# A change to a kernel

A Trainium2 kernel in raw Bass. Each change is traced through the code before it is run; then its result is given, and at the end why.

## The inputs

From the reference program:

~~~python
D_MODEL = 1024
BATCH = 1
SEQ = 1024
DEPTH = 1
MEM_LEN = 256
NORM_EPS = 1e-6
MLA_HEADS = 8
MLA_NOPE_DIM = 64
MLA_ROPE_DIM = 32
MLA_QK_DIM = MLA_NOPE_DIM + MLA_ROPE_DIM
MLA_V_DIM = 64
MLA_Q_RANK = 192
MLA_KV_RANK = 128
ROPE_BASE = 10000.0
Q_BLOCK = 128
HG_HEADS = 4
HG_KEY_DIM = 128
HG_VAL_DIM = 128
HG_CHUNK = 64
MLA_WIDTH = MLA_HEADS * MLA_V_DIM
HG_FWIDTH = HG_HEADS * HG_KEY_DIM
HG_WIDTH = HG_HEADS * HG_VAL_DIM
MIX_WIDTH = MLA_WIDTH + HG_WIDTH
IN_SIZES = (MLA_Q_RANK, MLA_KV_RANK, MLA_ROPE_DIM, HG_FWIDTH, HG_FWIDTH, HG_FWIDTH, HG_WIDTH, HG_WIDTH)
IN_WIDTH = sum(IN_SIZES)
X_HEADS = 4
X_HEAD_DIM = D_MODEL // X_HEADS
MOE_GROUPS = 8
MOE_PER_GROUP = 8
MOE_EXPERTS = MOE_GROUPS * MOE_PER_GROUP
MOE_TOP_K = 2
MOE_HIDDEN = 256
MOE_BLOCK = 128
_first_inputs = first_inputs
SSM_GROUP = 16
SSM_WIDTH = D_MODEL // 2
SSM_GROUPS = SSM_WIDTH // SSM_GROUP
SSM_STATE = 64
CONV_WIDTH = D_MODEL
CONV_K = 3
D_FF = 4 * D_MODEL
DT_MIN = 1e-3
DT_MAX = 1e-1
def setup_inputs(seed=0):
    out = dict(first_inputs(seed))
    for name, value in second_inputs(seed + 1).items():
        if name != "x":
            out[name + "_2"] = value
    return out
def setup_inputs(seed=0):
    import zlib
    import numpy as np
    out = dict(_drawn_inputs(seed))
    spreads = {}
    factors = {'norm_ffn': 8.0,
     'moe_w_group': 3.831,
     'moe_b_group': 8.0,
     'moe_w_expert': 4.103,
     'moe_b_expert': 8.0,
     'moe_w_gate': 3.809,
     'moe_w_up': 3.583,
     'moe_w_down': 3.585,
     'norm_mix_g_2': 59.373,
     'b_in_2': 59.419,
     'lam_re_2': 64.0,
     'lam_im_2': 64.0,
     'log_dt_2': 64.0,
     'ssm_b_re_2': 64.0,
     'ssm_b_im_2': 64.0,
     'ssm_c_re_2': 64.0,
     'ssm_c_im_2': 64.0,
     'ssm_d_2': 200.0,
     'w_glu_a_2': 3.276,
     'w_glu_b_2': 23.905,
     'conv_b_2': 200.0,
     'norm_mlp_g_2': 200.0,
     'norm_final_g_2': 22.885}
    for name, (base, spread) in spreads.items():
        noise = np.random.default_rng([zlib.crc32(name.encode()), seed]).standard_normal(out[name].shape)
        drawn = base * np.exp(spread * noise) if base else spread * noise
        out[name] = jnp.asarray(drawn.astype(out[name].dtype))
    for name, factor in factors.items():
        out[name] = (out[name] * factor).astype(out[name].dtype)
    return out
~~~

## The kernel

This version passes the check below. Parts that the changes do not touch are left out, as marked.

~~~python
import math
from contextlib import ExitStack
import numpy as np
import concourse.bass as bass
from concourse import mybir
P = 128
F32 = mybir.dt.float32
F32R = mybir.dt.float32r
BF16 = mybir.dt.bfloat16
I32 = mybir.dt.int32
ALU = mybir.AluOpType
ACT = mybir.ActivationFunctionType
AX = mybir.AxisListType.X
T = 1024
NT = T // P
D = 1024
KD = D // P
EPS = 1e-6
CH = 512
MH, NOPE, ROPE, VD = 8, 64, 32, 64
QK = NOPE + ROPE
QR, KVR = 192, 128
HALF = ROPE // 2
ROPE_BASE = 10000.0
HH, HK = 4, 128
LEVELS = 7
MASKED = 5
MEM = 256
XH, XD = 4, 256
G, PG, E, EH = 8, 8, 64, 256
# ... lines 31 to 45 left out
    def __init__(self, eng, sem, tally):
        self.eng, self.sem, self.tally = eng, sem, tally
# ... lines 48 to 52 left out
    def __init__(self, nc, ctx):
        self.nc, self.ctx, self.n, self.live, self.spent = nc, ctx, 0, [], []
        self.own = {}
        for e in ("vector", "scalar", "gpsimd", "tensor"):
            self.own[e] = (ctx.enter_context(nc.semaphore(f"{e}_step")), [0])
        self.arrived = [ctx.enter_context(nc.semaphore(f"weights{b}_arrived")) for b in range(2)]
        self.arrivals = [0, 0]
    def chain(self, name, eng):
        sem, tally = self.own[name]
        return Chain(eng, sem, tally)
    def sem(self, name):
        self.n += 1
        self.live.append(self.nc.alloc_semaphore(f"{name}_{self.n}"))
        return self.live[-1]
    def hold_sem(self, name):
        return self.ctx.enter_context(self.nc.semaphore(name))
# ... lines 69 to 76 left out
def sbuf(ctx, nc, name, shape, dt=F32):
    return ctx.enter_context(nc.sbuf_tensor(name, shape, dt))
# ... lines 79 to 90 left out
        def _(sp):
            for m in range(NT):
                sp.dma_start(x[:, m], rows[:, m]).then_inc(c.x_in[m], 16)
                if m == 0:
                    sp.dma_start(gain, a["norm_mix"].to_broadcast([P, D])).then_inc(c.gain_in, 16)
# ... lines 96 to 112 left out
    done = c.sem("loaded")
    with nc.Block() as block:
        @block.sync
        def _(sp):
            for dst, src in pairs:
                with nc.allow_non_contiguous_dma("small parameters"):
                    sp.dma_start(dst, src).then_inc(done, 16)
            sp.wait_ge(done, 16 * len(pairs))
def norm_transpose(c, name, src, dst, gain, tiles, keep=None):
# ... lines 122 to 172 left out
                def _(sp):
                    for m in range(tiles):
                        sp.wait_ge(row_ready, m + 1)
                        sp.dma_start(keep[m * P:(m + 1) * P, :], normed[:, m % 2]).then_inc(kept[m % 2], 16)
                    for b in range(2):
                        sp.wait_ge(kept[b], 16 * tiles // 2)
def norm_split(c, name, src, dst, gain, tiles, room=None, loads=(), arrived=None, fetch=None,
               gain_in=None, ahead=None, first=None):
    nc = c.nc
    c.recycle()
    blocks = [(t, m, parts, g) for t, parts, g, n in ([first] if first else []) + [(src, dst, gain, tiles)]
              for m in range(n)]
# ... lines 185 to 202 left out
            def _(sp):
                for i, (t, what) in enumerate(loads):
                    with nc.allow_non_contiguous_dma("small parameters"):
                        sp.dma_start(t, what).then_inc(others_in if i else gain_loaded, 16)
                if fetch:
                    fetch(sp)
                if len(loads) > 1:
                    sp.wait_ge(others_in, 16 * (len(loads) - 1))
# ... lines 211 to 263 left out
    def __init__(self, w, rows, src, evacuate, engine, tokens=None, then=None, finish=None, after=0,
                 ready=None):
        self.w, self.rows, self.evacuate, self.engine, self.then = w, rows, evacuate, engine, then
        self.src, self.nk, self.finish, self.after, self.ready = src, w.shape[1], finish, after, ready
        self.tokens = tokens or (lambda b: slice(b * P, (b + 1) * P))
class Stream:
    def __init__(self, c, ctx, name, kp=2, cuts=2):
        self.c, self.kp, self.cuts, self.started = c, kp, cuts, 0
        self.raw = sbuf(ctx, c.nc, f"{name}_raw", [P, 2, kp, CH])
        self.cut = sbuf(ctx, c.nc, f"{name}_cut", [P, cuts, 2, kp, CH])
# ... lines 274 to 278 left out
        for s, (_, _, w) in enumerate(self.pieces(jobs)[:2]):
            self.load(sp, s, w)
        self.started = 2
def project(c, name, stream, jobs, banks=8, source=None, side=None, following=None, fetch=None):
# ... lines 283 to 285 left out
    n, started, before = len(pieces), stream.started, list(c.arrivals)
# ... lines 287 to 289 left out
    with ExitStack() as ctx:
# ... lines 291 to 294 left out
        emptied = {e: c.sem(f"{name}_{e}_emptied") for e in ("scalar", "vector")}
# ... lines 296 to 321 left out
        def serve(eng, make, mine):
# ... lines 323 to 328 left out
            for s, (i, k, _) in enumerate(pieces):
# ... lines 330 to 340 left out
                if last and job.finish and mine == "vector":
                    for b in range(banks):
                        eng.wait_ge(emptied["scalar"], banks * order[i] + b + 1)
# ... lines 344 to 346 left out
        with nc.Block() as block:
# ... lines 348 to 366 left out
            def _(pool):
                c.clear()
                if side:
                    side.gpsimd(pool)
            @block.tensor
            def _(pe):
                for s, (i, first, _) in enumerate(pieces):
# ... lines 374 to 381 left out
                    for b in range(banks):
                        if i and first == 0:
                            pe.wait_ge(emptied[jobs[i - 1].engine], banks * order[i - 1] + b + 1)
# ... lines 385 to 403 left out
            def _(act):
                serve(act, make_high, "scalar")
            @block.vector
            def _(dve):
                serve(dve, make_low, "vector")
def columns(w, i, width=CH):
    return w.rearrange("(k p) n -> p k n", p=P)[:, :, i * width:(i + 1) * width]
def turn_split(c, name, items, parts):
    nc = c.nc
    c.recycle()
    with ExitStack() as ctx:
        ps = psum(ctx, nc, f"{name}_ps", 8)
        turned, high_ready, emptied = [c.sem(f"{name}_{x}") for x in ("turned", "high_ready", "emptied")]
        sums = lambda n: ps[:, n % 8].rearrange("p (k t) -> p k t", t=P)
        with nc.Block() as block:
            @block.tensor
            def _(pe):
                for n, tiles in enumerate(items):
                    if n >= 8:
                        pe.wait_ge(emptied, n - 7)
                    for q, a in enumerate(tiles):
                        ins = nc.tensor.transpose(ps[:, n % 8, q * P:(q + 1) * P], a, c.ident[:])
                    ins.then_inc(turned, 1)
            @block.scalar
            def _(act):
                for n in range(len(items)):
                    act.wait_ge(turned, n + 1)
                    nc.scalar.activation(parts(n)[0].bitcast(F32R), sums(n), ACT.Copy).then_inc(high_ready, 1)
            @block.vector
            def _(dve):
                for n in range(len(items)):
                    dve.wait_ge(high_ready, n + 1)
                    high, low = parts(n)
                    nc.vector.tensor_tensor(low.bitcast(F32R), sums(n), high, ALU.subtract).then_inc(emptied, 1)
def turn(c, name, items, evacuate):
    nc = c.nc
    c.recycle()
    with ExitStack() as ctx:
# ... lines 442 to 444 left out
        def run(eng, copy, parity):
            for n in range(parity, len(items), 2):
                eng.wait_ge(turned, n + 1)
                evacuate(n, ps[:, n % 8], copy).then_inc(out[parity], 1)
        with nc.Block() as block:
            @block.tensor
            def _(pe):
                for n, parts in enumerate(items):
                    if n >= 8:
                        pe.wait_ge(out[n % 2], n // 2 - 3)
                    for q, a in enumerate(parts):
                        rows, cols = a.shape[0], a.shape[-1]
                        ins = nc.tensor.transpose(ps[:cols, n % 8, q * P:q * P + rows], a, c.ident[:rows, :rows])
                    ins.then_inc(turned, 1)
            @block.scalar
            def _(act):
                run(act, lambda o, i: nc.scalar.activation(o, i, ACT.Copy), 0)
            @block.vector
            def _(dve):
                run(dve, lambda o, i: nc.vector.tensor_copy(o, i), 1)
def attention(c, name, heads, keys, qT, kT, v, out, scale, width):
# ... lines 466 to 471 left out
    with ExitStack() as ctx:
# ... lines 473 to 478 left out
        bias = sbuf(ctx, nc, f"{name}_bias", [P, n])
# ... lines 480 to 492 left out
        with nc.Block() as block:
            @block.tensor
            def _(pe):
# ... lines 496 to 515 left out
                def mix(i):
                    h, m = divmod(i, NT)
                    for done in copied:
                        pe.wait_ge(done, i + 1)
# ... lines 520 to 555 left out
            def _(act):
                def exps(i):
# ... lines 558 to 560 left out
                    nc.scalar.activation(probs[:, i % 2].rearrange("p (s k) -> p s k", k=sb_),
                                         ps_s[i % 2][:, :, :sb_], ACT.Exp, bias=bias[:, i:i + 1],
                                         scale=scale, accum_out=total[:, i:i + 1]).then_inc(probs_ready, 1)
# ... lines 564 to 568 left out
def head_pairs(c, name, qT, kT, v, room, mixT, rq):
# ... lines 570 to 577 left out
    with ExitStack() as ctx:
# ... lines 579 to 583 left out
        top, bias, total, inv = [sbuf(ctx, nc, f"{name}_{x}", [P, n]) for x in ("top", "bias", "total", "inv")]
# ... lines 585 to 678 left out
def group_norm(c, name, x, sq, ssq, width, gain):
# ... lines 680 to 683 left out
    with nc.Block() as block:
        @block.vector
        def _(dve):
            do = c.chain("vector", dve)
            do(nc.vector.tensor_tensor(sq, x, x, ALU.mult))
            nc.vector.tensor_reduce(ssq, sq, AX, ALU.add).then_inc(meaned, 1)
            dve.wait_ge(rooted, 1)
            do(nc.vector.reciprocal(ssq, ssq))
            do(nc.vector.tensor_tensor(x, x, ssq.unsqueeze(2).to_broadcast([P, g, width]), ALU.mult))
            if gain is not None:
                do(nc.vector.tensor_tensor(x, x, gain.to_broadcast([P, g, width]), ALU.mult))
        @block.scalar
        def _(act):
            act.wait_ge(meaned, 1)
            nc.scalar.activation(ssq, ssq, ACT.Sqrt, bias=c.eps[:, 0:1], scale=1.0 / width).then_inc(rooted, 1)
def wide_norm(c, name, x, junk, ssq, width, gain, store=None):
# ... lines 700 to 703 left out
    with nc.Block() as block:
        @block.scalar
        def _(act):
            do = c.chain("scalar", act)
            for m in range(tiles):
                for g in range(groups):
                    n = m * groups + g
                    do(nc.scalar.activation(junk, x[:, m, g], ACT.Square, accum_out=ssq[:, n:n + 1]))
            nc.scalar.activation(ssq, ssq, ACT.Sqrt, bias=c.eps[:, 0:1], scale=1.0 / width).then_inc(rooted, 1)
        @block.vector
        def _(dve):
            do = c.chain("vector", dve)
# ... lines 716 to 725 left out
            def _(sp):
                out, stored = store
                for m in range(tiles):
                    sp.wait_ge(scaled, m + 1)
                    sp.dma_start(out[:, m], x[:, m, 0]).then_inc(stored, 16)
                sp.wait_ge(stored, 16 * tiles)
def reduce_angle(nc, do, ang, tmp):
    do(nc.vector.tensor_scalar(tmp, ang, 1.0 / TWO_PI, ROUND, ALU.mult, ALU.add))
    do(nc.vector.tensor_scalar(tmp, tmp, -ROUND, None, ALU.add))
# ... lines 735 to 773 stand in the diff
    STEPS = LEVELS + 4
    with ExitStack() as ctx:
        s = lambda n, shape: sbuf(ctx, nc, f"hg_{n}", shape)
# ... lines 777 to 785 stand in the diff
            "merged", "turned", "copied", "update", "stepped", "summed", "evacuated")]
        wide = lambda a, which: ps[:, 4 * a + 2 * which:4 * a + 2 * which + 2, :].rearrange(
            "p b (c t) -> p (b c) t", t=P)
        def operand(t, l, chunk=None):
            w = 2 << l
            blocks, first = (T // w, 0) if chunk is None else (P // w, chunk * P)
            return view(t, first, [[w, blocks], [t.ap[1][0] + w // 2, 2], [1, w // 2]])
        def decays(a, h, l):
            if l % 2:
                return whole[:, a, :, :T >> l]
            return keep[:, :, h, :T >> l]
# ... lines 797 to 805 left out
                    if 0 <= r < 2:
                        step(a, r, 2 * r + a, i)
        with nc.Block() as block:
            @block.sync
# ... lines 810 to 823 stand in the diff
                            act.wait_ge(keys_grown[a], LEVELS * r + i)
                        act.wait_ge(product[a], (LEVELS + 1) * r + i + 1)
                        w = 2 << i
                        nc.scalar.activation(mine[:, a].rearrange("p (n two w) -> p n two w", two=2, w=w // 2),
                                             operand(key[:, :, h], i), ACT.Copy).then_inc(gathered[a], 1)
# ... lines 829 to 842 left out
                        act.wait_ge(summed[a], r + 1)
                        nc.scalar.activation(out[:, :, h * HK:(h + 1) * HK], wide(a, 0),
                                             ACT.Copy).then_inc(evacuated[a], 1)
                over_steps(step)
# ... lines 847 to 853 stand in the diff
                    for d in range(2):
                        nc.vector.tensor_tensor(queries[:, a, 1 - d], q[:, h], keep[:, d, h],
                                                ALU.mult).then_inc(seeded[a], 1)
                def level(a, r, h, l):
                    done = (LEVELS + 1) * r
# ... lines 859 to 863 left out
                    o = operand(key[:, :, h], l)
                    nc.vector.tensor_tensor(o, o, beside(a, h, l, False), ALU.mult).then_inc(keys_grown[a], 1)
                    if l == 0:
                        dve.wait_ge(product[a], done + 1)
                        nc.vector.tensor_tensor(pairT[:, a], wide(a, 0),
                                                c.ident[:].unsqueeze(1).to_broadcast([P, NT, P]),
                                                ALU.mult).then_inc(placed[a], 1)
                        dve.wait_ge(seeded[a], 3 * (r + 1))
                    dve.wait_ge(product[a], done + l + 2)
                    o = operand(queries[:, a], l)
                    nc.vector.tensor_tensor(o, o, beside(a, h, l, True), ALU.mult).then_inc(queries_grown[a], 1)
                    f = decays(a, h, l)
                    pairs = f.rearrange("p d (n two) -> p d n two", two=2)
# ... lines 877 to 882 stand in the diff
                            wide(a, (l + 1) % 2)).then_inc(placed[a], 1)
                def states(a, r, h):
                    if r + a:
# ... lines 886 to 908 left out
            def _(pe):
                def step(a, r, h, i):
# ... lines 911 to 919 left out
                    elif i <= LEVELS:
# ... lines 921 to 924 left out
                        else:
                            pe.wait_ge(queries_grown[a], LEVELS * r + l)
                            pe.wait_ge(placed[a], (MASKED + 1) * r + min(l, MASKED + 1))
# ... lines 928 to 947 left out
                    else:
                        pe.wait_ge(stepped[a], 2 * NT * (r + 1))
                        for t in range(NT):
                            nc.tensor.matmul(wide(a, 0)[:, t], pairT[:, a, t], values[:, t, hv],
                                             start=True, stop=False)
                            for d in range(2):
                                ins = nc.tensor.matmul(wide(a, 0)[:, t], queries[:, a, 1 - d, t * P:(t + 1) * P],
# ... lines 955 to 957 left out
class Side:
    banks, ps, piece = 0, None, 0
    def turn(self, steps, s, share):
        self.piece = 10 ** 6 if s is None else s
        left = 10 ** 6 if s is None else share
        while left > 0:
            cost = next(steps, None)
            if cost is None:
                break
            left -= cost
# ... lines 968 to 972 left out
        pass
    def sync(self, sp, s):
        pass
# ... lines 976 to 985 stand in the diff
        self.pos = room[:, 6 * half:6 * half + NT]
        self.junk = room[:, 7 * half:7 * half + QR + KVR + ROPE]
# ... lines 988 to 993 stand in the diff
        self.turn(self.dve, s, 2.5)
    def scalar(self, act, s):
        if self.act is None:
            self.act = self.scalar_steps(act)
        self.turn(self.act, s, 1.5)
    def scalar_steps(self, act):
        nc = self.c.nc
        while self.piece < 2 * KD:
            yield None
        act.wait_ge(self.emptied["scalar"], NT)
        do = self.c.chain("scalar", act)
        parts = ((0, QR, self.rstd[:, 0]), (QR, KVR, self.rstd[:, 1]), (QR + KVR, ROPE, self.under))
        for m in range(NT):
            for first, n, ssq in parts:
                ins = nc.scalar.activation(self.junk[:, first:first + n], self.mla_in[:, m, first:first + n], ACT.Square,
# ... lines 1009 to 1015 left out
        for i, n in enumerate((QR, KVR)):
            nc.scalar.activation(self.rstd[:, i], self.rstd[:, i], ACT.Sqrt, bias=self.c.eps[:, 0:1],
                                 scale=1.0 / n).then_inc(self.rooted, 1)
        act.wait_ge(self.angle_ready, 1)
# ... lines 1020 to 1028 stand in the diff
            do(nc.vector.tensor_scalar(self.ang[:, :, j], self.pos, freq, None, ALU.mult))
            yield 0.2
        reduce_angle(nc, do, self.ang, self.t)
        yield 1.2
# ... lines 1033 to 1038 left out
        while self.piece < 2 * KD + 16:
# ... lines 1040 to 1044 left out
        rotary_tables(nc, do, self.tables, self.cos, self.sin, self.kn)
        yield 1.0
        y = [self.mla_in[:, :, QR + KVR + i * HALF:QR + KVR + (i + 1) * HALF] for i in range(2)]
# ... lines 1048 to 1050 left out
        do(nc.vector.tensor_tensor(y[0], a, b, ALU.subtract))
        do(nc.vector.tensor_tensor(y[1], p, q, ALU.add))
        yield 1.5
def rotary_tables(nc, do, tables, cos, sin, gain):
    for t, trig, h in zip(tables, (cos, sin, cos, sin), (0, 1, 1, 0)):
        do(nc.vector.tensor_tensor(t, trig, gain[:, h * HALF:(h + 1) * HALF].unsqueeze(1).to_broadcast(
            [P, NT, HALF]), ALU.mult))
def mla_prepare(c, a, mla_in, side, qn, gains, onorm, values, gate, hT, scratch, qT, kT, v, rq):
# ... lines 1059 to 1078 left out
    with ExitStack() as ctx:
# ... lines 1080 to 1095 left out
        def bank(item, eng=None):
# ... lines 1097 to 1103 left out
        with nc.Block() as block:
            @block.sync
            def _(sp):
                for t, src in ((wqa[:], a["mla_w_q_up"][0, 0:P, :]), (wqb[:], a["mla_w_q_up"][0, P:QR, :]),
                               (wkv[:], a["mla_w_kv_up"][0])):
                    sp.dma_start(t, src).then_inc(w_in, 16)
# ... lines 1110 to 1155 left out
            def _(act):
                def hg_square(m):
                    if m >= 2:
                        act.wait_ge(hg_summed, m - 1)
                    nc.scalar.activation(hg_sq[m % 2], heads(values[:, m]), ACT.Square).then_inc(hg_squared, 1)
                def hg_root(m):
                    act.wait_ge(hg_summed, m + 1)
                    nc.scalar.activation(hg_r[:, m], hg_r[:, m], ACT.Sqrt, bias=c.eps[:, 0:1],
                                         scale=1.0 / HK).then_inc(hg_rooted, 1)
# ... lines 1165 to 1167 left out
                for i in range(NT + 1):
                    if i < NT:
# ... lines 1170 to 1175 left out
                        nc.scalar.activation(two(q[i % 2]), qs, ACT.Copy,
                                             scale=side.rstd[:, 0, i:i + 1]).then_inc(q_copied, 1)
# ... lines 1178 to 1180 left out
                        nc.scalar.activation(k_sq[i % 2], kv[:, :, 0:NOPE], ACT.Square,
                                             scale=side.rstd[:, 1, i:i + 1]).then_inc(k_squared, 1)
                        nc.scalar.activation(v[:, i], kv[:, :, NOPE:], ACT.Copy,
                                             scale=side.rstd[:, 1, i:i + 1]).then_inc(v_taken, 1)
                        act.wait_ge(k_summed, i + 1)
                        nc.scalar.activation(rk[:, i], rk[:, i], ACT.Sqrt, bias=side.under[:, i:i + 1],
                                             scale=1.0 / QK).then_inc(k_rooted, 1)
                        if i >= 2:
                            act.wait_ge(q_summed, i - 1)
                        nc.scalar.activation(two(q_sq[i % 2]), qs, ACT.Square,
                                             scale=side.rstd[:, 0, i:i + 1]).then_inc(q_squared, 1)
                    if i:
                        for j in range(2):
                            ps, sem = bank(("q", i - 1, j), act)
# ... lines 1195 to 1197 left out
                    if i < NT:
                        act.wait_ge(q_summed, i + 1)
                        nc.scalar.activation(rq[:, :, i], rq[:, :, i], ACT.Sqrt, bias=c.eps[:, 0:1],
                                             scale=1.0 / QK).then_inc(q_rooted, 1)
                        if i + 2 < NT:
                            hg_square(i + 2)
                        ps, sem = bank(("hg", i), act)
# ... lines 1205 to 1209 left out
            def _(dve):
                do = c.chain("vector", dve)
                wide = lambda t, n: t.unsqueeze(2).to_broadcast([P, MH, n])
                def take_low(m):
                    ps, sem = bank(("low", m), dve)
# ... lines 1215 to 1235 left out
                for i in range(NT + 1):
# ... lines 1237 to 1253 left out
                    if i:
                        for j in range(2):
                            ps, sem = bank(("k", i - 1, j), dve)
# ... lines 1257 to 1269 left out
            def _(pool):
                do = c.chain("gpsimd", pool)
                def gate_gain(m):
                    g = heads(gate[:, m])
                    nc.gpsimd.tensor_tensor(g, g, onorm.to_broadcast([P, HH, HK]), ALU.mult).then_inc(gated, 1)
# ... lines 1275 to 1277 left out
                for m in range(NT):
# ... lines 1279 to 1282 left out
                    tmp = [rope_room[:, i * MH * HALF:(i + 1) * MH * HALF].rearrange("p (h d) -> p h d", d=HALF)
# ... lines 1284 to 1289 left out
                    nc.gpsimd.tensor_tensor(y[1], tmp[2], tmp[3], ALU.add).then_inc(q_roped, 1)
                    if m + 2 < NT:
                        gate_gain(m + 2)
def mix_first(c, a, x):
    nc = c.nc
    with ExitStack() as ctx:
# ... lines 1296 to 1299 left out
        mla_in = s("mla_in", [P, NT, QR + KVR + ROPE])
# ... lines 1301 to 1305 left out
        lies = lambda n, shape, kb: nc.alloc_sbuf_tensor_at(n, shape, F32, offset=home + 1024 * kb)
        with ExitStack() as hg:
            s = lambda n, shape, dt=F32: sbuf(hg, nc, n, shape, dt)
            key, q = lies("hg_key", [P, 2, HH, T], 0), lies("hg_q", [P, HH, T], 32)
            lbl, lb, lb1 = s("lb_logits", [P, 2, 2, HH]), s("lb", [P, 2, HH]), s("lb1", [P, 2, HH])
            onorm = s("hg_onorm", [P, 1, HK])
            logf = x[:].rearrange("p (d h) t -> p d h t", d=2)
            posi = s("rope_posi", [P, NT, 2 if a["positions"].dtype != I32 else 1], I32)
            cos, sin = s("rope_cos", [P, NT, HALF]), s("rope_sin", [P, NT, HALF])
            qn, kn = s("mla_qn", [P, ROPE]), s("mla_kn", [P, ROPE])
# ... lines 1316 to 1318 left out
            values = s("hg_values", [P, NT, HH * HK])
            gate = s("hg_gate", [P, NT, HH * HK])
# ... lines 1321 to 1337 left out
            jobs += [Job(part(3), True, pair, lambda b, ps: nc.vector.tensor_copy(values[:, b], ps), "vector"),
                     Job(part(4), True, pair, lambda b, ps: nc.scalar.activation(gate[:, b], ps, ACT.Silu), "scalar")]
            with low_:
                stream = Stream(c, low_, "mix_w", kp=1, cuts=3)
                room = values[:].rearrange("p m v -> p (m v)")
                gain = room[:, 3 * D:4 * D]
                make_constants(c, a, x, gain)
                small = [(lbl[:, r, d], a["hg_lb_logits"][r, d].rearrange("(h p) -> p h", p=P))
# ... lines 1346 to 1350 left out
                small += [(posi[:], positions.rearrange("(m p two) -> p m two", p=P, two=posi.shape[-1]))]
                small += [(t[:], a[n][0, NOPE:].unsqueeze(0).to_broadcast([P, ROPE]))
                          for t, n in ((qn, "mla_q_norm"), (kn, "mla_k_norm"))]
# ... lines 1354 to 1357 left out
                small_in = c.hold_sem("hg_parameters_in")
# ... lines 1359 to 1362 left out
                            sp.dma_start(t, what).then_inc(small_in, 16)
                    sp.wait_ge(small_in, 16 * len(small))
                    sp.wait_ge(c.gain_in, 16)
# ... lines 1366 to 1387 stand in the diff
                   x[:].rearrange("p m d -> p (m d)").rearrange("p (j e q) -> p j e q", e=2, q=CH), hT, rq)
        own.close()
        with ExitStack() as w_:
            pair = [sbuf(w_, nc, f"mix_out_{n}", [P, KD, T]) for n in ("high", "low")]
# ... lines 1392 to 1399 left out
def add_jobs(c, src, w, x, back=None):
# ... lines 1401 to 1408 left out
    return [Job(columns(w, i), True, src, add(i), "vector") for i in range(D // CH)]
class MemoryRows:
    TOP = 16 * 1024
    def __init__(self, c, a):
# ... lines 1413 to 1416 left out
        self.gains = nc.alloc_sbuf_tensor_at("x_gains", [P, 2, D], F32, offset=at + 4 * D * MEM // P)
        self.probsT = nc.alloc_sbuf_tensor_at("x_probsT", [P, 2, MEM // P, CH], F32, offset=at)
        self.probs = nc.alloc_sbuf_tensor_at("x_probs", [P, 3, MEM], F32, offset=at + 8 * 1024)
        self.fetched = c.hold_sem("memory_fetched")
    def fetch(self, sp):
        a = self.a
        for t, src in ((self.mem[:], a["mem"][0].rearrange("(m p) d -> p m d", p=P)),
                       (self.gains[:, 0], a["norm_mem"].to_broadcast([P, D])),
                       (self.gains[:, 1], a["norm_cross"].to_broadcast([P, D]))):
            sp.dma_start(t, src).then_inc(self.fetched, 16)
class KeyNorm(Side):
    def __init__(self, c, kv, q, ssq, q_ssq, squares, junk, gain, other):
        self.c, self.kv, self.q, self.ssq, self.q_ssq, self.gain, self.other = c, kv, q, ssq, q_ssq, gain, other
        self.squares, self.junk = squares, junk
        self.dve = self.act = None
        self.summed, self.rooted, self.q_summed = [c.hold_sem(f"x_k_{n}") for n in ("summed", "rooted", "q_summed")]
# ... lines 1433 to 1444 left out
        do = self.c.chain("vector", dve)
# ... lines 1446 to 1458 left out
    def scalar_steps(self, act):
# ... lines 1460 to 1463 left out
        nc.scalar.activation(self.ssq, self.ssq, ACT.Sqrt, bias=self.c.eps[:, 0:1],
                             scale=1.0 / XD).then_inc(self.rooted, 1)
        yield 1.0
        do = self.c.chain("scalar", act)
        for h in range(XH):
            while self.piece < 4 * (h // 2 + 1):
                yield None
            for m in range(NT):
                act.wait_ge(self.emptied["vector"], NT * (h // 2) + m + 1)
# ... lines 1473 to 1478 left out
def memory_attention(c, name, q, kv, kT, qT, gain, q_ssq, out, rows):
# ... lines 1480 to 1486 left out
    items = [("k", m, g) for m in range(nk) for g in range(2)] + [("q", m, g) for g in range(2) for m in range(NT)]
    with ExitStack() as ctx:
# ... lines 1489 to 1491 left out
        top, bias, total, inv = [sbuf(ctx, nc, f"{name}_{x}", [P, n]) for x in ("top", "bias", "total", "inv")]
# ... lines 1493 to 1519 left out
        with nc.Block() as block:
            @block.tensor
            def _(pe):
                for k, (what, m, g) in enumerate(items):
                    if k >= 6:
                        pe.wait_ge(taken_in[k % 2], k // 2 - 2)
                    src = kv if what == "k" else q
# ... lines 1527 to 1530 left out
                def scores(i):
                    h, m = place(i)
                    if i == 0:
                        for e in range(2):
                            pe.wait_ge(taken_in[e], len(items) // 2)
# ... lines 1536 to 1569 left out
            def _(dve):
# ... lines 1571 to 1587 left out
                def store(g):
                    h, half = divmod(g * per, NT)
                    for d in range(2):
                        dve.wait_ge(high_ready, 2 * g + d + 1)
                        at = (slice(None), 2 * h + d, slice(half * P, half * P + CH))
                        nc.vector.tensor_tensor(low[at].bitcast(F32R), ps_o[:, (2 * g + d) % 3], high[at],
                                                ALU.subtract).then_inc(stored, 1)
# ... lines 1595 to 1604 left out
            def _(act):
                nc.scalar.activation(q_ssq, q_ssq, ACT.Sqrt, bias=c.eps[:, 0:1], scale=1.0 / XD).then_inc(rooted, 1)
                take_in(act, 0, lambda o, t: nc.scalar.activation(o, t, ACT.Copy))
                def exps(i):
# ... lines 1609 to 1612 left out
                    nc.scalar.activation(probs[:, i % 3], ps_s[:, i % 3, :MEM], ACT.Exp, bias=bias[:, i:i + 1],
                                         scale=q_ssq[:, h, m:m + 1], accum_out=total[:, i:i + 1]).then_inc(
                                             probs_ready, 1)
                def split(g):
                    h, half = divmod(g * per, NT)
# ... lines 1618 to 1629 left out
def cross_first(c, a, x):
# ... lines 1631 to 1633 left out
    with ExitStack() as ctx:
# ... lines 1635 to 1646 left out
        def job(src, dst, i, w, engine):
            copy = (lambda o, t: nc.scalar.activation(o, t, ACT.Copy)) if engine == "scalar" else (
# ... lines 1649 to 1653 left out
        small_in = c.hold_sem("x_gains_in")
        small = [(t[:], a[w][0].rearrange("(j p) -> p j", p=P)) for t, w in ((gain, "x_q_norm"), (other, "x_k_norm"))]
        room = q[:].rearrange("p m d -> p (m d)")[:, 0:3 * D]
        def fetch(sp):
            stream.begin(sp, kv_jobs)
            with nc.allow_non_contiguous_dma("small parameters"):
                for t, src in small:
                    sp.dma_start(t, src).then_inc(small_in, 16)
# ... lines 1662 to 1676 left out
def router_logits(c, a, x, hT, gain, weights, xn, wr, bias, lg):
    nc = c.nc
    c.recycle(0)
    NE = G + E
# ... lines 1681 to 1686 left out
    with ExitStack() as ctx:
# ... lines 1688 to 1699 left out
        with nc.Block() as block:
            @block.sync
            def _(sp):
                with nc.allow_non_contiguous_dma("small parameters"):
                    for t, src in loads:
                        sp.dma_start(t, src).then_inc(loaded, 16)
                for n in range(2):
                    load_expert_weights(sp, a, weights, n, 2, 2 * n)
                for b in range(BUF):
                    sp.wait_ge(kept[b], 16 * len(range(b, NT, BUF)))
            @block.scalar
            def _(act):
                def root(m):
                    nc.scalar.activation(junk[:], x[:, m], ACT.Square, accum_out=ssq[:, m:m + 1]).then_inc(summed, 1)
                    act.wait_ge(summed, m + 1)
                    nc.scalar.activation(rstd[:, m:m + 1], ssq[:, m:m + 1], ACT.Sqrt, bias=c.eps[:, 0:1],
                                         scale=1.0 / D).then_inc(rooted, 1)
# ... lines 1717 to 1792 left out
        room = s("rt_room", [P, 4 * NT * E])
# ... lines 1794 to 1802 left out
        both, ones, before = s("rt_both", [P, NT, E], BF16), s("rt_ones", [P, P], BF16), s("rt_before", [P, P], BF16)
# ... lines 1804 to 1813 left out
            def _(sp):
                load_expert_weights(sp, a, weights, 2, 2, 4)
# ... lines 1816 to 1827 left out
            def _(act):
                for k, t in enumerate((ex, m2)):
                    act.wait_ge(exps, k + 1)
                    nc.scalar.activation(t[:], t[:], ACT.Exp).then_inc(exps_done, 1)
# ... lines 1832 to 1929 left out
def load_expert_weights(sp, a, weights, w, parts, expert, before=(lambda: None, lambda: None)):
# ... lines 1931 to 1938 left out
        src = a["moe_w_down"][0, bass.ds(expert + h, 1)].rearrange("o (p k) n -> p (o k n)", p=P)
        sp.dma_start(wd[:, w * parts + h].rearrange("p k n -> p (k n)"), src).then_inc(d_in[w], 16)
class ExpertSteps:
    def __init__(self, c, ctx, name, a, xn, y, gain, slot_tok, slot_row, depth, small, parts, slots, weights=None, like=None):
        self.nc, self.c, self.a, self.xn, self.y, self.gain = c.nc, c, a, xn, y, gain
        self.depth, self.small, self.parts, self.slots = depth, small, parts, slots
# ... lines 1945 to 2028 left out
        for half in range(D // CH):
# ... lines 2030 to 2077 left out
def moe_first(c, a, x):
    nc = c.nc
    xn = nc.dram_tensor("ffn_rows", [T, D], F32).ap()
    y = nc.dram_tensor("expert_results", [2 * T, D], F32).ap()
    with ExitStack() as ctx:
# ... lines 2083 to 2088 left out
        with ExitStack() as tmp:
            NE = G + E
# ... lines 2091 to 2103 left out
                def _(sp):
                    def body(n, b, use):
                        if not isinstance(n, int) or n >= 3:
                            st.load_weights(sp, n, b, n * 2)
                    over_blocks(sp, body)
# ... lines 2109 to 2149 left out
                def _(act):
                    st.gate(act, 0, 0)
                    def body(n, b, use):
                        if nxt := ahead(n, b, use, 1):
                            st.gate(act, *nxt[:2])
                        st.take_result(act, n, b, use)
                    over_blocks(act, body)
# ... lines 2157 to 2168 left out
                def _(sp):
                    def body(j):
                        e = sp.value_load(ov_expert[0:1, bass.ds(j, 1)], min_val=0, max_val=E - 1)
                        st.load_weights(sp, j, 0, e)
                    each(sp, body)
                @block.gpsimd
                def _(pool):
                    def body(j):
                        st.gather(pool, j, 0, j + PAIRED)
                        st.scatter(pool, j, 0, j + PAIRED, j)
                        pool.wait_ge(st.scattered[0], 16 * j + 16)
                        pool.sem_inc(blocks_out, 1)
                    each(pool, body)
                @block.tensor
                def _(pe):
                    def body(j):
                        st.turn_rows(pe, j, 0, j)
                        st.up(pe, j, 0, j)
                        st.turn_hidden(pe, j, 0)
                        st.down(pe, j, 0, j)
                    each(pe, body)
                @block.vector
                def _(dve):
                    def body(j):
                        st.take_rowsT(dve, j, 0)
                        st.take_hidden(dve, j, 0)
                        st.take_hiddenT(dve, j, 0)
                    each(dve, body)
                @block.scalar
                def _(act):
                    def body(j):
                        st.gate(act, j, 0)
                        st.take_result(act, j, 0, j)
                    each(act, body)
# ... lines 2203 to 2210 left out
                def _(sp):
                    for m in range(NT):
                        sp.dma_start(got[:, m], src[:, m]).then_inc(arrived[m], 16)
# ... lines 2214 to 2226 left out
    small = [t[:, i * PAIRS:(i + 1) * PAIRS] for i in range(3)]
# ... lines 2228 to 2236 left out
        for dst, src in ((lr, a["lam_re_2"][0, two::2].rearrange("q n -> n q")),
                         (li, a["lam_im_2"][0, two::2].rearrange("q n -> n q")),
                         (dt, a["log_dt_2"][0, two::2].unsqueeze(0).to_broadcast([SN, PAIRS])),
                         (br, a["ssm_b_re_2"][0, two::2].rearrange("q n c -> n q c")),
                         (bi, a["ssm_b_im_2"][0, two::2].rearrange("q n c -> n q c"))):
# ... lines 2242 to 2267 left out
        self.tmp, self.tmp_pool = second[:, 2048:2048 + n], second[:, 4352:4352 + n]
# ... lines 2269 to 2280 left out
        blocks = lambda t, n: t.rearrange("p (g n) -> p g n", n=n)
# ... lines 2282 to 2329 left out
    def __init__(self, c, convolve, source, high, low):
        self.c, self.convolve, self.source, self.high, self.low = c, convolve, source, high, low
        self.high_ready, self.low_ready = c.hold_sem("conv_high_ready"), c.hold_sem("conv_low_ready")
        self.dve = self.act = None
# ... lines 2334 to 2361 left out
    def __init__(self, c, y, z, high, low):
        self.c, self.y, self.z, self.high, self.low = c, y, z, high, low
        self.dve = self.act = self.pe = None
        self.gelu_ready, self.made, self.high_ready = [c.hold_sem(f"z_{n}") for n in ("gelu_ready", "made", "high_ready")]
        self.took = c.hold_sem("z_taken")
# ... lines 2367 to 2427 left out
    def __init__(self, spaces):
        self.x = spaces
        self.dve = self.act = None
# ... lines 2431 to 2444 left out
        nc.scalar.activation(x.rho, x.size, ACT.Exp, scale=float(SJ)).then_inc(x.trig_ready, 1)
# ... lines 2446 to 2451 left out
        do = x.c.chain("vector", dve)
# ... lines 2453 to 2472 left out
        done = 1
# ... lines 2474 to 2507 left out
        do = x.c.chain("gpsimd", pool)
# ... lines 2509 to 2516 left out
    def __init__(self, spaces):
        self.x = spaces
        self.dve = self.act = self.pe = self.sp = None
# ... lines 2520 to 2682 left out
        do = x.c.chain("gpsimd", pool)
# ... lines 2684 to 2689 left out
        do = x.c.chain("vector", dve)
# ... lines 2691 to 2793 left out
        gate = x[:].rearrange("p m d -> p (m d)").rearrange("p (k t) -> p k t", k=KD)
# ... lines 2795 to 2878 left out
                def _(sp):
                    sp.wait_ge(moved, 16)
# ... lines 2881 to 2897 left out
        do = c.chain("scalar", nc.scalar)
# ... lines 2899 to 2934 left out
            def _(sp):
                sp.dma_start(gain[:], a["norm_final_g_2"].unsqueeze(0).to_broadcast([P, D])).then_inc(gain_in, 16)
                for m in range(NT):
                    sp.wait_ge(scaled, m + 1)
                    sp.dma_start(out[:, m], x[:, m]).then_inc(c.stored, 16)
                sp.wait_ge(c.stored, 16 * NT)
            @block.scalar
            def _(act):
                for m in range(NT):
                    nc.scalar.activation(junk[:], x[:, m], ACT.Square, accum_out=ssq[:, m:m + 1]).then_inc(summed, 1)
                    act.wait_ge(summed, m + 1)
                    nc.scalar.activation(rstd[:, m:m + 1], ssq[:, m:m + 1], ACT.Sqrt, bias=c.eps[:, 0:1],
                                         scale=1.0 / D).then_inc(rooted, 1)
            @block.vector
            def _(dve):
                dve.wait_ge(gain_in, 16)
                for m in range(NT):
                    dve.wait_ge(rooted, m + 1)
                    nc.vector.reciprocal(rstd[:, m:m + 1], rstd[:, m:m + 1]).then_inc(inverted, 1)
                    dve.wait_ge(inverted, m + 1)
                    nc.vector.scalar_tensor_tensor(x[:, m], x[:, m], rstd[:, m:m + 1], gain[:],
                                                   ALU.mult, ALU.mult).then_inc(scaled, 1)
# ... lines 2957 to 2963 left out
def program(nc, a, out, stages=("mix", "cross", "moe", "mix2", "mlp", "final")):
    with ExitStack() as ctx:
# ... lines 2966 to 2968 left out
        c.relaid = nc.dram_tensor("s5_laid_out", [P, S5_RAW + 8 * P], F32).ap()
        x, c.x_cut = twins(ctx, nc, "x", "x_cut", [P, NT, D])
        c.ident, c.ones, c.before, c.row = [sbuf(ctx, nc, n, [P, P]) for n in ("ident", "ones", "before", "row")]
# ... lines 2972 to 2978 left out
                def _(sp):
                    sp.dma_start(out[0].rearrange("(m p) d -> p m d", p=P), x[:]).then_inc(c.stored, 16)
                    sp.wait_ge(c.stored, 16)
# ... lines 2982 to 2998 left out
~~~

## The check

Each version is built for the chip and then run in the instruction-level simulator with its race detector on. The run must end, and the outputs must be finite and agree with the reference within bounds. A version can fail by a data race, a semaphore race, a deadlock, NaN or inf, wrong values, a read of memory that it has not written, or a refusal by the build. The simulator fills memory that was never written with NaN and refuses most reads of bytes that still belong to an earlier tile.

## Change 1, to the kernel above

~~~diff
--- before.py
+++ after.py
@@ -735,39 +735,24 @@
     for part in (PI_A, PI_B, PI_C):
         do(nc.vector.scalar_tensor_tensor(ang, tmp, -part, ang, ALU.mult, ALU.add))
     do(nc.vector.tensor_scalar(ang, ang, math.pi, -math.pi, ALU.min, ALU.max))
-def level_masks(c, ctx):
+def level_masks(c, pool, mask, square, done):
     nc = c.nc
-    mask = sbuf(ctx, nc, "mask", [P, MASKED, P])
-    with ExitStack() as tmp:
-        half = sbuf(tmp, nc, "mask_half", [P, MASKED, P])
-        base = sbuf(tmp, nc, "mask_base", [P, MASKED, P])
-        halfT = sbuf(tmp, nc, "mask_halfT", [P, MASKED, P])
-        baseT = sbuf(tmp, nc, "mask_baseT", [P, MASKED, P])
-        with nc.Block() as block:
-            @block.gpsimd
-            def _(pool):
-                for l in range(MASKED):
-                    w = 2 << l
-                    nc.gpsimd.iota(base[:, l], [[w, P // w], [0, w]], base=0, channel_multiplier=0,
-                                   allow_small_or_imprecise_dtypes=True)
-                    nc.gpsimd.iota(half[:, l], [[w // 2, 2 * P // w], [0, w // 2]], base=0,
-                                   channel_multiplier=0, allow_small_or_imprecise_dtypes=True)
-        items = [[src[:, l]] for src in (base, half) for l in range(MASKED)]
-        def out(n, bank, copy):
-            return copy((baseT if n < MASKED else halfT)[:, n % MASKED], bank[:, :P])
-        turn(c, "masks", items, out)
-        with nc.Block() as block:
-            @block.vector
-            def _(dve):
-                do = c.chain("vector", dve)
-                do(nc.vector.tensor_tensor(base[:], base[:], baseT[:], ALU.is_equal))
-                do(nc.vector.tensor_tensor(half[:], half[:], halfT[:], ALU.not_equal))
-                do(nc.vector.tensor_tensor(mask[:], base[:], half[:], ALU.mult))
-    return mask
+    do = c.chain("gpsimd", pool)
+    smaller = c.ident[:]
+    for l in range(MASKED):
+        w = 2 << l
+        now = square[:, l % 2]
+        blocks = lambda t: t.rearrange("p (n w) -> p n w", w=w)
+        do(nc.gpsimd.affine_select(out=blocks(now), in_=blocks(c.ones[:]), compare_op=ALU.is_ge, fill=0.0,
+                                   base=0, pattern=[[-w, P // w], [0, w]], channel_multiplier=1))
+        do(nc.gpsimd.affine_select(out=blocks(now), in_=blocks(now), compare_op=ALU.is_ge, fill=0.0,
+                                   base=w - 1, pattern=[[w, P // w], [0, w]], channel_multiplier=-1))
+        nc.gpsimd.tensor_tensor(mask[:, l], now, smaller, ALU.subtract).then_inc(done, 1)
+        smaller = now
 def view(t, offset, dims):
     a = t[:] if not isinstance(t, bass.AP) else t
     return bass.AP(tensor=a.tensor, offset=a.offset + offset, ap=[list(a.ap[0])] + [list(d) for d in dims])
-def hgrn(c, inputs, q, keep, key, values, lb, lb1, mask, queries, out, lies):
+def hgrn(c, inputs, q, keep, key, values, queries, out, lies):
     nc = c.nc
     c.recycle(0)
     LAG = 5
@@ -777,9 +762,10 @@
         whole, mine = lies("hg_whole", [P, 2, 2, T // 2], 48), lies("hg_mine", [P, 2, T], 56)
         pairT, kdT = lies("hg_pairT", [P, 2, NT, P], 64), lies("hg_kdT", [P, 2, NT, P], 72)
         state = s("state", [P, 2, NT, P])
+        mask, square = s("mask", [P, MASKED, P]), s("square", [P, 2, P])
         ps = psum(ctx, nc, "hg_ps", 8)
         per_slot = lambda n: [c.sem(f"hg_{n}{a}") for a in range(2)]
-        prepared = c.sem("hg_prepared")
+        mask_made = c.sem("hg_mask_made")
         seeded, product, keys_grown, gathered, queries_grown, placed, corners = [per_slot(n) for n in (
             "seeded", "product", "keys_grown", "gathered", "queries_grown", "placed", "corners")]
         merged, turned, copied, update, stepped, summed, evacuated = [per_slot(n) for n in (
@@ -810,14 +796,11 @@
             def _(sp):
                 with nc.allow_non_contiguous_dma("small parameters"):
                     c.relays = s5_relay(sp, inputs, c.relaid, c.relay)
+            @block.gpsimd
+            def _(pool):
+                level_masks(c, pool, mask, square, mask_made)
             @block.scalar
             def _(act):
-                for h in range(HH):
-                    for d in range(2):
-                        nc.scalar.activation(keep[:, d, h], keep[:, d, h], ACT.Identity, bias=lb[:, d, h:h + 1],
-                                             scale=lb1[:, d, h:h + 1]).then_inc(prepared, 1)
-                        nc.scalar.activation(key[:, d, h], key[:, d, h], ACT.Identity,
-                                             scale=lb1[:, d, h:h + 1]).then_inc(prepared, 1)
                 def step(a, r, h, i):
                     if i < LEVELS:
                         if i:
@@ -847,7 +830,6 @@
             @block.vector
             def _(dve):
                 def seed(a, r, h):
-                    dve.wait_ge(prepared, 4 * (h + 1))
                     if r:
                         dve.wait_ge(summed[a], r)
                     nc.vector.tensor_tensor(mine[:, a], key[:, 0, h], key[:, 1, h], ALU.add).then_inc(seeded[a], 1)
@@ -877,6 +859,7 @@
                     nc.vector.tensor_tensor(decays(a, h, l + 1), pairs[:, :, :, 0], pairs[:, :, :, 1],
                                             ALU.mult).then_inc(merged[a], 1)
                     if l < MASKED:
+                        dve.wait_ge(mask_made, l + 1)
                         dve.wait_ge(placed[a], (MASKED + 1) * r + l + 1)
                         nc.vector.copy_predicated(
                             pairT[:, a], mask[:, l].bitcast(I32).unsqueeze(1).to_broadcast([P, NT, P]),
@@ -976,10 +959,12 @@
     def gpsimd(self, pool):
         pass
 class RopeTables(Side):
-    def __init__(self, c, mla_in, posi, cos, sin, kn, small, gains, room):
+    def __init__(self, c, mla_in, posi, cos, sin, kn, small, gains, room, bounds, keep, key):
         self.c, self.mla_in, self.posi, self.cos, self.sin, self.kn = c, mla_in, posi, cos, sin, kn
         self.rstd, self.under = small[:, 0:2], small[:, 2]
         self.gain, self.other = gains
+        self.logits, self.lb, self.lb1 = bounds
+        self.keep, self.key = keep, key
         half = NT * HALF
         take = lambda i: room[:, i * half:(i + 1) * half].rearrange("p (m d) -> p m d", d=HALF)
         self.ang, self.t, self.tables = take(0), take(1), [take(2 + i) for i in range(4)]
@@ -988,6 +973,7 @@
         self.dve = self.act = None
         self.angle_ready, self.trig_ready, self.summed, self.rooted = [
             c.hold_sem(f"rope_{n}") for n in ("angle_ready", "trig_ready", "summed", "rooted")]
+        self.apart, self.bounded = c.hold_sem("bounds_apart"), c.hold_sem("bounds_ready")
     def vector(self, dve, s):
         if self.dve is None:
             self.dve = self.vector_steps(dve)
@@ -1020,9 +1006,27 @@
         nc.scalar.activation(self.sin, self.ang, ACT.Sin).then_inc(self.trig_ready, 1)
         nc.scalar.activation(self.cos, self.t, ACT.Sin).then_inc(self.trig_ready, 1)
         yield 4.0
+        act.wait_ge(self.apart, 1)
+        nc.scalar.activation(self.lb1, self.lb, ACT.Sigmoid, scale=-1.0).then_inc(self.bounded, 1)
+        act.wait_ge(self.bounded, 1)
+        nc.scalar.activation(self.lb, self.lb, ACT.Sigmoid).then_inc(self.bounded, 1)
+        act.wait_ge(self.bounded, 2)
+        yield 1.0
+        for d in range(2):
+            while self.piece < (3 + d) * KD:
+                yield None
+            act.wait_ge(self.emptied["scalar"], (3 + d) * NT)
+            for h in range(HH):
+                nc.scalar.activation(self.keep[:, d, h], self.keep[:, d, h], ACT.Identity,
+                                     bias=self.lb[:, d, h:h + 1], scale=self.lb1[:, d, h:h + 1])
+                yield 1.2
+                nc.scalar.activation(self.key[:, d, h], self.key[:, d, h], ACT.Identity,
+                                     scale=self.lb1[:, d, h:h + 1])
+                yield 1.2
     def vector_steps(self, dve):
         nc = self.c.nc
         do = self.c.chain("vector", dve)
+        nc.vector.tensor_tensor(self.lb, self.logits[:, 0], self.logits[:, 1], ALU.subtract).then_inc(self.apart, 1)
         do(nc.vector.tensor_copy(self.pos, self.posi))
         for j in range(HALF):
             freq = float(np.float32(1.0) / np.float32(ROPE_BASE ** (j / HALF)))
@@ -1366,22 +1370,10 @@
                 norm_split(c, "mix", x, pair, gain, NT, room[:, :3 * D], fetch=fetch,
                            arrived=[(c.x_in[m], 16) for m in range(NT)], gain_in=(c.gain_in, 16))
                 rope = RopeTables(c, mla_in, posi[:, :, 0], cos[:], sin[:], kn[:], scales[:], (qg[:], kg[:]),
-                                  gate[:].rearrange("p m v -> p (m v)"))
+                                  gate[:].rearrange("p m v -> p (m v)"), (lbl[:], lb[:], lb1[:]), logf, key)
                 project(c, "mix_in", stream, jobs, side=rope)
-            mask = level_masks(c, hg)
-            with nc.Block() as block:
-                @block.vector
-                def _(dve):
-                    do = c.chain("vector", dve)
-                    do(nc.vector.tensor_tensor(lb[:], lbl[:, 0], lbl[:, 1], ALU.subtract))
-            with nc.Block() as block:
-                @block.scalar
-                def _(act):
-                    do = c.chain("scalar", act)
-                    do(nc.scalar.activation(lb1[:], lb[:], ACT.Sigmoid, scale=-1.0))
-                    do(nc.scalar.activation(lb[:], lb[:], ACT.Sigmoid))
             queries = hT[:, 0:4].rearrange("p (a d) t -> p a d t", a=2)
-            hgrn(c, a, q, logf, key, values, lb, lb1, mask, queries, values, lies)
+            hgrn(c, a, q, logf, key, values, queries, values, lies)
             mla_prepare(c, a, mla_in[:], rope, qn[:], (qga[:], qgb[:], kvg[:]), onorm[:], values[:], gate[:], hT,
                         x[:].rearrange("p m d -> p (m d)"), qT[:], kT[:], v[:], rq[:])
         head_pairs(c, "mla_attn", qT, kT, v,
~~~

### Trace

1. The diff, in order.
 - `level_masks` becomes a GpSimd routine using `c.ones`, `c.ident`, `mask`, `square` and semaphore `done`. The iota/turn/compare version goes, with its blocks and four temporaries.
 - `hgrn` loses `lb, lb1, mask` and allocates `mask` [P,5,128] and `square` [P,2,128]; `mask_made` replaces `prepared`.
 - A gpsimd block is added; the scalar scaling loop goes.
 - `seed` loses its wait on `prepared`.
 - `level` gains a wait on `mask_made` for l below 5.
 - `RopeTables` takes `bounds`, `keep`, `key` and gets semaphores `apart` and `bounded`.
 - `scalar_steps` gains the sigmoids and the scaling loop; `vector_steps` gains the subtraction.
 - `mix_first` passes the new arguments and drops the mask call and two blocks.

2. Mask values. At l=0, w=2, the first select keeps where p - 2n >= 0 and the second where 1 + 2n - p >= 0. Together they leave ones where row p lies in column block n, and 0 elsewhere. Subtracting `c.ident` leaves the two off-diagonal cells of each block. At l=2, w=8, the 8-wide blocks minus the 4-wide blocks (`smaller`) leave the cross-half cells. At l=4, w=32 minus 16. The old mask was same w-block times different half-block, the same set. The nested subtraction gives exactly 0.0 or 1.0, so `mask[:, l].bitcast(I32)` is zero or nonzero as before. This takes `c.ones` to hold ones; its fill is in left-out lines, and the name says so.

3. Operands on GpSimd. `now`, `mask`, `c.ident` and `c.ones` are SBUF fp32. No PSUM operand appears, as the Trainium skill's PSUM page demands for this engine. The patterns [[-w, 128/w],[0,w]] match the (n w) view: 64 by 2 at l=0, 4 by 32 at l=4.

4. Order inside the mask chain. Both selects go through `do`, so the second sees the first and the subtraction sees the second. The subtraction increments only `done`, and nothing waits on it in the pool queue. Can level l+1 overwrite what it reads? At l=1 the subtraction reads `square[:,1]` and `square[:,0]`; level 2 then writes `square[:,0]` with no wait. This is write-after-read on one engine. The skill's GPSIMD page says each core starts N+1 only when it has finished its share of N, and its hazard concerns partitions another core wrote. Here core k reads and writes its own 16 partitions in both instructions; `affine_select` is partition-local in its data, taking only the index from the channel. On the chip the read precedes the write. A detector demanding a semaphore even here would object. This is the one unguarded reuse in the routine, and it repeats at l=1, 2 and 3.

5. Mask consumer. `dve.wait_ge(mask_made, l + 1)` stands before `copy_predicated` of `mask[:, l]`. The only increments are five from the pool, in order: value 1 for level 0, 5 for level 4. GpSimd waits on no DVE work in this block, so no cycle forms. Each mask row is written once and stays.

6. Bounds. `small_in` is waited for by sync in an earlier block, so `lbl` has landed. DVE writes `lb` and increments `apart` to 1; scalar waits 1. `lb1 = sigmoid(-lb)` raises `bounded` to 1, and the wait for 1 precedes the overwrite of `lb`, closing that write-after-read. The second raises it to 2, waited before any scaling. The DVE subtraction is the first instruction of its generator, so the wait does not depend on later scalar work. Does the following DVE op touch `lb`? It writes `pos`, inside the gate room. Closed.

7. Scaling and its input. With kp=1 each job has KD=8 pieces. For d=0 the loop waits for piece 24, then `emptied["scalar"]` at 24; for d=1 piece 32 and value 32. Could scalar wait on an evacuation still behind it in its own queue? Pieces 24 and 32 are the starts of jobs 3 and 4. If jobs 0 to 3 are the mla inputs and parts 0 to 2, all evacuated by scalar at their last piece, the counts are 8, 16, 24, 32, exactly enough. The old wait for NT shows the mla job is scalar's first, and the tail shows part(3) on vector and part(4) on scalar. The list's head is left out, so the match is consistent but not proven.

8. Does another engine still touch `keep` or `key` during the project? `serve` has a vector `finish` that waits for scalar's evacuations; which jobs use it is left out. No printed line shows DVE reading `keep` there. Different (d,h) slices are disjoint, and `keep[:, d, h]` is scaled once from its own value. The key scaling reads `lb1` only. No printed access collides.

9. Tail of the side work. Sixteen scaling activations at 1.2 with a share of 1.5 per piece may not all fit; `turn` with s None gives 10^6 and sets the piece to 10^6, draining the generator. The call lies in left-out lines. The new steps follow the trig steps, so `trig_ready` and the DVE rotary work are not held back.

10. Removed waits. `prepared` covered scalar to DVE inside `hgrn`. The writes now fall in the project's block, and `seed` runs in a later block; the old code passed `lb` from a vector block to a scalar block in the same way, with no semaphore. The new scaling activations carry no increment, but the block's end covers them. The PE and scalar readers of `key` are likewise later.

11. Space and semaphores. `hgrn` grows by `square`, 1024 bytes per partition, since `mask` merely moves; 10 KiB of temporaries vanish outside it. Dropping `turn` drops a `recycle` call, while `hgrn` still begins with `c.recycle(0)`. Its body is left out, and no printed count approaches the limit.

12. Weighing. The mask algebra holds, the bounds chain is fully waited, and the scaling thresholds fit the job order. The riskiest new access is the `square` overwrite of step 4, closed by per-core program order on the same partitions. Next comes the exact `(3 + d) * NT` wait, closed as far as printed by the piece threshold beside it. The forecast is a pass, the residual risk being a race report.

Verdict before the run: it passes the check (chance of passing: 71 in 100).

### Result

The version failed with a data race.

~~~text
RaceCondition: Single-core race (core 0)
WRITE(hg_square) without proper synchronization with prior op READ(hg_square) which is Pool instruction #18, but this WRITE is only synchronized with Pool instructions through #17.
Prior Instruction I-2218 :  PL TensorTensor wait:S[gpsimd_step]>=11 out=[dt.float32@hg_mask_set+128:[[640, 128], [1, 128]]] in=[dt.float32@hg_square_set+128:[[256, 128], [1, 128]], dt.float32@hg_square_set:[[256, 128], [1, 128]]] op=AluOpType.subtract  update:S[hg_mask_made_18]++1
Current Instruction I-2219 :  PL TensorScalarAffineSelect out=[dt.float32@hg_square_set:[[256, 128], [1, 128]]] in=[R[Pool_zero], dt.float32@ones_set:[[128, 128], [1, 128]]] base=0 pattern=[[-8, 16], [0, 8]] channel_multiplier=1 compare_op=AluOpType.is_ge fill_value=nan  update:S[gpsimd_step]++1
~~~

## Trying a fix

Step 4 found this: I-2218 is level 1's subtraction, which reads `hg_square` slot 0, and I-2219, level 2's first select, overwrites it with no wait. The pool must wait on `done` after each subtraction; this also covers levels 3 and 4, and keeps one increment per level for `mask_made`.

~~~diff
--- before.py
+++ after.py
@@ -749,4 +749,5 @@
                                    base=w - 1, pattern=[[w, P // w], [0, w]], channel_multiplier=-1))
         nc.gpsimd.tensor_tensor(mask[:, l], now, smaller, ALU.subtract).then_inc(done, 1)
+        pool.wait_ge(done, l + 1)
         smaller = now
 def view(t, offset, dims):
~~~

After level l the pool waits for the count l + 1, which its own subtraction has just supplied, so every later select follows the reads of both slots and no cycle can form. The counts seen by DVE, the space and the number of semaphores stay the same. The remaining risk is a second fault in the moved scaling: its thresholds rest on left-out jobs, and its activations carry no increment, like the old iotas. Chance of passing: 80 in 100.

The patched version passed the check.

The run confirms that waiting on `done` inside the pool's loop removes the race; the patched version was not run on a chip. The wait is a real order and cures the reported race. "The pool must wait on `done` after each subtraction" is too strong: level 4's subtraction precedes no reuse, and level 1's wait would also cover level 0's. What it gives up is the overlap of a subtraction with the next level's first select.

## Why change 1 failed

The deciding rule comes from the message: a Pool write over a Pool read needs proper synchronization (a wait or an explicit drain), program order being insufficient. The chain's last wait, for level 1's second select, does not cover the subtraction issued after it, because the subtraction raises `done` instead and the pool does not wait on that. Before the change the pool reused no slot: each `iota` wrote its own slice, and the compares ran on DVE through `do`.

By the engine's own order a chip would not meet this race; only the checker objects. All these operands start at partition 0 and span 128, so each core overwrites only partitions that it read itself, and the Trainium skill's GPSIMD page says a core starts N+1 once it finishes its share of N. Here the page and the message differ in strictness.

The trace in hindsight. Step 4 found the exact pair and the missing wait, and even wrote "A detector demanding a semaphore even here would object." It then left the question open, and step 12 treated it as "closed by per-core program order on the same partitions". That argument answers for the chip. The check is a race detector, and it was assumed to credit queue order without testing that.

The printed code pointed the other way: both selects of each level go through `do`, and the subtraction is the one instruction of the routine outside it. Step 12 did call this overwrite the riskiest access; the missing wait should have turned the forecast to a race.

The patched version keeps the unincremented scaling activations of step 10, the thresholds of step 7 and the space of step 11, so the check accepts those. It settles nothing about them on a chip, which was not run.

To carry over. When one instruction in a same-engine chain signals a different semaphore from the chain's, check whether the next write to a reused slot waits on that semaphore, or on something ordered after that instruction's completion. Judge it by the race detector's rule as well as by the engine's per-core order.
